# A change to a kernel

A Trainium2 kernel in Tile. Each change is traced through the code before it is run; then its result is given, and at the end why.

## The inputs

From the reference program:

~~~python
D_MODEL = 1024
BATCH = 1
SEQ = 512
DEPTH = 2
CTX_LEN = 256
GRID_W = 64
HEAD_DIM = 64
N_HEADS = D_MODEL // HEAD_DIM
A_GROUPS = N_HEADS // 4
B_HEADS = (N_HEADS - A_GROUPS) // 2
C_HEADS = N_HEADS - A_GROUPS - B_HEADS
A_WIDTH = A_GROUPS * HEAD_DIM
B_WIDTH = B_HEADS * HEAD_DIM
C_WIDTH = C_HEADS * HEAD_DIM
MIX_WIDTH = A_WIDTH + B_WIDTH + C_WIDTH
A_CHUNK = 128
WIN_ROWS = 8
WIN_COLS = 16
C_CHUNK = 64
C_CONV = 3
D_FF = ((8 * D_MODEL + 3 * 256 - 1) // (3 * 256)) * 256
N_MOD = 6
ROPE_BASE = 10000.0
EPS = 1e-6
SPLITS = (A_WIDTH, A_WIDTH,
          B_WIDTH, B_WIDTH, B_WIDTH,
          C_WIDTH, C_WIDTH, C_WIDTH, C_WIDTH,
          4 * C_HEADS)
IN_COLS = sum(SPLITS)
kernel_name = 'hybrid_gmlp_natten_mlstm_dit_block'
_drawn_inputs = setup_inputs
def setup_inputs(seed: int = 0) -> dict:
    key = jax.random.key(seed)
    ks = jax.random.split(key, 24)
    f32 = jnp.float32
    nrm = lambda k, shape, s: jax.random.normal(k, shape, f32) * s
    gate_i = nrm(ks[14], (DEPTH, 2, C_HEADS), 0.1)
    gate_f = jnp.linspace(3.0, 6.0, C_HEADS, dtype=f32) + nrm(ks[15], (DEPTH, 2, C_HEADS), 0.1)
    c_gate_b = jnp.stack([gate_i[:, 0], gate_f[:, 0], gate_i[:, 1], gate_f[:, 1]], axis=1)
    return {
        'x': nrm(ks[0], (BATCH, SEQ, D_MODEL), 1.0),
        'c': nrm(ks[1], (BATCH, D_MODEL), 1.0),
        'ctx': nrm(ks[2], (BATCH, CTX_LEN, D_MODEL), 1.0),
        'c_ctx': nrm(ks[3], (D_MODEL,), 1.0),
        'w_mod': nrm(ks[4], (DEPTH, D_MODEL, N_MOD * D_MODEL), 0.5 * D_MODEL ** -0.5),
        'b_mod': nrm(ks[5], (DEPTH, N_MOD * D_MODEL), 0.02),
        'norm1_g': 1.0 + nrm(ks[6], (DEPTH, D_MODEL), 0.02),
        'w_in': nrm(ks[7], (DEPTH, D_MODEL, IN_COLS), D_MODEL ** -0.5),
        'a_ln_g': 1.0 + nrm(ks[8], (DEPTH, A_GROUPS, HEAD_DIM), 0.02),
        'a_ln_b': nrm(ks[9], (DEPTH, A_GROUPS, HEAD_DIM), 0.02),
        'a_ws': nrm(ks[10], (DEPTH, A_GROUPS, A_CHUNK, A_CHUNK), A_CHUNK ** -0.5),
        'a_bs': 1.0 + nrm(ks[11], (DEPTH, A_GROUPS, A_CHUNK), 0.02),
        'b_rpb': nrm(ks[12], (DEPTH, B_HEADS, 2 * WIN_ROWS - 1, 2 * WIN_COLS - 1), 0.02),
        'c_conv_w': nrm(ks[13], (DEPTH, C_CONV, 2 * C_WIDTH), C_CONV ** -0.5),
        'c_conv_b': nrm(ks[16], (DEPTH, 2 * C_WIDTH), 0.02),
        'c_gate_b': c_gate_b,
        'w_out': nrm(ks[17], (DEPTH, MIX_WIDTH, D_MODEL), MIX_WIDTH ** -0.5),
        'norm2_g': 1.0 + nrm(ks[18], (DEPTH, D_MODEL), 0.02),
        'w_gate': nrm(ks[19], (DEPTH, D_MODEL, D_FF), D_MODEL ** -0.5),
        'w_up': nrm(ks[20], (DEPTH, D_MODEL, D_FF), D_MODEL ** -0.5),
        'w_down': nrm(ks[21], (DEPTH, D_FF, D_MODEL), D_FF ** -0.5),
        'final_g': 1.0 + nrm(ks[22], (D_MODEL,), 0.02),
    }
def setup_inputs(seed=0):
    import zlib
    import numpy as np
    out = dict(_drawn_inputs(seed))
    spreads = {}
    factors = {'a_ln_g': 24.559,
     'a_ln_b': 22.07,
     'a_bs': 23.591,
     'b_rpb': 200.0,
     'norm2_g': 4.895,
     'final_g': 23.353,
     'ctx': 2.739,
     'c_conv_b': 3.986}
    for name, (base, spread) in spreads.items():
        noise = np.random.default_rng([zlib.crc32(name.encode()), seed]).standard_normal(out[name].shape)
        drawn = base * np.exp(spread * noise) if base else spread * noise
        out[name] = __import__('jax').numpy.asarray(drawn.astype(out[name].dtype))
    for name, factor in factors.items():
        out[name] = (out[name] * factor).astype(out[name].dtype)
    return out
~~~

## The kernel

This version passes the check below. Parts that the changes do not touch are left out, as marked.

~~~python
from contextlib import ExitStack
import numpy as np
import concourse.bass as bass
import concourse.tile as tile
from concourse import mybir
from concourse._compat import with_exitstack
F32 = mybir.dt.float32
F32R = mybir.dt.float32r
AF = mybir.ActivationFunctionType
ALU = mybir.AluOpType
AX = mybir.AxisListType
PSUM = bass.MemoryType.PSUM
DRAM = bass.MemoryType.DRAM
D = 1024
KD = 8
NL = 512
NC = 256
EPS = 1e-6
ZU = 780
NSMALL = 48 + 8 + 8 + 18 + 6 + 24 + 8
C_ID, C_ONE, C_SUM, C_COS, C_SIN, C_SEL, NCONST = 0, 128, 129, 131, 643, 1155, 1219
FF_PIECES = [(0, 8), (8, 8), (16, 6)]
FF0_PIECES = [(f, 2) for f in range(0, 22, 2)]
HN = 384
KORD = [0, 2, 4, 6, 1, 3, 5, 7]
XA = (3, 7)
TRAIL = [(7, 1), (7, 1), (4, 2), (4, 2)]
HOLD = 2
FILL_MIX, FILL_FF = 2, 1
ORDERS = (
# ... lines 31 to 38 left out
FWD, BWD = [0, 1, 2, 3, 4, 5], [1, 0, 5, 4, 3, 2]
@with_exitstack
def tile_backbone(ctx: ExitStack, tc: tile.TileContext, A, out):
    nc = tc.nc
    te, ve, ac, gp, sp = nc.tensor, nc.vector, nc.scalar, nc.gpsimd, nc.sync
    const = ctx.enter_context(tc.tile_pool(name="const", bufs=1))
    par = ctx.enter_context(tc.tile_pool(name="par", bufs=1))
    hyp = ctx.enter_context(tc.tile_pool(name="hy", bufs=1))
    wraw = ctx.enter_context(tc.tile_pool(name="wraw", bufs=4))
    whl = ctx.enter_context(tc.tile_pool(name="whl", bufs=3))
    zc = ctx.enter_context(tc.tile_pool(name="zc", bufs=18))
    za = ctx.enter_context(tc.tile_pool(name="za", bufs=7))
    wk = ctx.enter_context(tc.tile_pool(name="wk", bufs=9))
    tok = ctx.enter_context(tc.tile_pool(name="tok", bufs=1))
    st = ctx.enter_context(tc.tile_pool(name="st", bufs=3))
    mm = ctx.enter_context(tc.tile_pool(name="mm", bufs=3, space=PSUM))
    mx = ctx.enter_context(tc.tile_pool(name="mx", bufs=4, space=PSUM))
    md = ctx.enter_context(tc.tile_pool(name="md", bufs=1, space=PSUM))
    drp = ctx.enter_context(tc.tile_pool(name="drp", bufs=1, space=DRAM))
    cst = const.tile([128, C_SEL], F32, name="cst")
# ... lines 59 to 64 left out
    sel = const.tile([128, 64], F32R, name="sel")
    selp = const.tile([128, 2, 6, 64], F32R, name="selp")
    eps_c = const.tile([128, 1], F32, name="eps_c")
    ve.memset(eps_c, EPS)
    def late_consts():
        link(sp.dma_start(out=cst[:, C_COS:C_SEL], in_=A["consts"][:, C_COS:C_SEL]))
        raw = wkt("selraw")[:, 0:64]
        link(sp.dma_start(out=raw, in_=A["consts"][:, C_SEL:NCONST]))
        ve.tensor_copy(out=sel, in_=raw)
        ve.tensor_copy(
            out=selp,
            in_=raw.rearrange("p (d s) -> p d s", d=2)[:, :, 0:6]
            .unsqueeze(3).to_broadcast([128, 2, 6, 64]),
        )
    scr = const.tile([128, 1], F32, name="scr")
    def preload(func, prev=()):
        i = ac.activation(out=scr, in_=eps_c, func=func)
        tc.keep_in_program_order(i)
        for j in prev:
            after(i, j)
    def pst(pool, name="ps"):
        return pool.tile([128, 512], F32, tag="ps", name=name)
    def wkt(name="wk"):
        return wk.tile([128, 512], F32, tag="wk", name=name)
    def small(n, name="sm"):
        return st.tile([128, n], F32, tag="sm%d" % n, name=name)
    def zct(name, dt=F32):
        return zc.tile([128, ZU], dt, tag="z", name=name)
    def zat(name, dt=F32):
        return za.tile([128, 768], dt, tag="z", name=name)
    def split(hi, lo, src):
        ac.activation(out=hi, in_=src, func=AF.Copy)
        ve.tensor_tensor(out=lo, in0=src, in1=hi.bitcast(F32), op=ALU.subtract)
# ... lines 98 to 101 left out
    def link(i):
        if chain[0] is not None:
            after(i, chain[0])
            chain[0] = i
    def wload(src):
        n = src.shape[-1]
        raw = wraw.tile([128, 1024], F32, tag="w", name="wraw")
        link(sp.dma_start(out=raw[:, 0:n], in_=src))
        hi = whl.tile([128, 1024], F32R, tag="whi", name="whi")
        lo = whl.tile([128, 1024], F32R, tag="wlo", name="wlo")
        ac.activation(out=hi[:, 0:n], in_=raw[:, 0:n], func=AF.Copy)
        ve.tensor_tensor(out=lo[:, 0:n], in0=raw[:, 0:n], in1=hi[:, 0:n].bitcast(F32), op=ALU.subtract)
        return hi, lo
    def after(m, prev):
        tc.add_manual_dep(
            m.ins, prev.ins.name,
            mybir.DependencyInfo(mybir.DependencyClass.NoSync, mybir.DependencyReason.DATA), reason="psum group order")
    def dense(w, nk, parts, pool, ncol=128, share=None):
        hi, lo = w
        pss = []
        for i, (_, _, T) in enumerate(parts):
# ... lines 123 to 145 left out
        for _ in range(min(len(fill), fill_rate[0])):
# ... lines 147 to 151 left out
    def mod_tile(l):
        return par.tile([128, 48, 2], F32, tag="modT%d" % l, name="modT")
# ... lines 154 to 156 left out
        first = None
# ... lines 158 to 181 left out
    c_all = const.tile([128, 2, D], F32, name="c_all")
    def mod_steps(l, vs, single=False):
        modT, sm = mods[l], smalls[l]
        nts = {v: 1 if l == 1 and v >= 2 else 2 for v in vs}
        if single:
            items = [(v, i, (t,)) for v in vs for i in range(KD) for t in range(nts[v])]
        else:
            items = [(v, i, range(nts[v])) for v in vs for i in range(KD)]
        def step(v, i, ts):
            raw = wraw.tile([128, D], F32, tag="w", name="wmod")
            (gp if single else sp).dma_start(out=raw, in_=A["w_mod"][l, v, i])
            nt = nts[v]
            for t in ts:
                ve.scalar_tensor_tensor(
                    out=wraw.tile([128, D], F32, tag="w", name="junk") if t < ts[-1] else raw, in0=raw, scalar=1.0, in1=c_all[:, t, :], op0=ALU.mult, op1=ALU.mult,
                    accum_out=modT[:, v * 8 + i, t:t + 1])
            if i == KD - 1 and ts[-1] == nt - 1:
                rows = modT[:, v * 8:v * 8 + 8, 0:nt]
                ve.tensor_tensor(
                    out=rows, in0=rows, in1=sm["bmod"][:, v * 8:v * 8 + 8].unsqueeze(2).to_broadcast([128, 8, nt]), op=ALU.add)
                if v in (1, 4):
                    dst, ng = (a1s[l], sm["n1"]) if v == 1 else (a2s[l], sm["n2"])
                    ve.scalar_tensor_tensor(
                        out=dst[:, :, 0:nt], in0=rows, scalar=1.0, in1=ng.unsqueeze(2).to_broadcast([128, 8, nt]),
                        op0=ALU.add, op1=ALU.mult)
        return [lambda a=a: step(*a) for a in items]
    def load_small(l):
        t = par.tile([128, NSMALL], F32, tag="small%d" % l, name="small")
        link(sp.dma_start(out=t, in_=A["small"][l]))
        o, v = 0, {}
        for n, w in (("bmod", 48), ("n1", 8), ("n2", 8), ("cw", 18), ("cb", 6), ("gb", 24), ("fg", 8)):
            v[n] = t[:, o:o + w]
            o += w
        return v
    class Sumsq:
        def __init__(self, T, eng):
            self.T, self.eng, self.n = T, eng, 0
            self.acc = self.tmp("cs", "sqacc")
        def tmp(self, tag, name):
            if self.T > 390:
                return wkt(name)
            return wk.tile([128, 390], F32, tag=tag, name=name, bufs=2)
        def add(self, xk):
            T, acc = self.T, self.acc
            if self.n == 0:
                ac.activation(out=acc[:, 0:T], in_=xk, func=AF.Square)
            else:
                sq = self.tmp("bias", "sq")
                ac.activation(out=sq[:, 0:T], in_=xk, func=AF.Square)
                (ve if self.n == KD - 1 else self.eng).tensor_tensor(
                    out=acc[:, 0:T], in0=acc[:, 0:T], in1=sq[:, 0:T], op=ALU.add)
            self.n += 1
        def finish(self, tag, bcast=True):
            ps = pst(mx, "msps")
            for i in range(self.T // 128):
                te.matmul(out=ps[:, i:i + 1], lhsT=self.acc[:, i * 128:(i + 1) * 128], rhs=one_col)
            return rms_bc(ps, self.T, tag, bcast)
    def rms_bc(ps, T, tag, bcast=True):
# ... lines 240 to 242 left out
        ve.reciprocal(out=r[:, 0:nt], in_=r[:, 0:nt])
# ... lines 244 to 250 left out
        bc = wkt("rb")[:, 0:T] if T > 390 else wk.tile([128, 390], F32, tag="cs", name="rb", bufs=2)[:, 0:T]
        ac.activation(out=bc, in_=bp[:, 0:T], func=AF.Copy)
        return bc
    def modulate(k, xk, bc, T, hi, lo, a_t, modT, shrow, s, second):
        if second:
            t = wk.tile([128, 390], F32, tag="bias", name="hn", bufs=2)[:, 0:T]
        else:
            t = wkt("hn")[:, 0:T]
        sh = modT[:, shrow * 8 + k, s:s + 1]
        sc = a_t[:, k, s:s + 1]
        ve.scalar_tensor_tensor(out=t, in0=xk, scalar=sc, in1=bc, op0=ALU.mult, op1=ALU.mult)
        ia = ac.activation(out=hi, in_=t, func=AF.Identity, bias=sh)
        iv = ve.scalar_tensor_tensor(out=lo, in0=t, scalar=sh, in1=hi.bitcast(F32), op0=ALU.add, op1=ALU.subtract)
        return ia, iv
    def hy_tiles(lat, ctxp):
        t = {}
        if lat:
            t["lh"] = hyp.tile([128, KD, NL], F32R, tag="lh", name="lh")
            t["ll"] = hyp.tile([128, KD, NL], F32R, tag="ll", name="ll")
        if ctxp:
            t["ch"] = hyp.tile([128, KD, NC], F32R, tag="ch", name="ch")
            t["cl"] = hyp.tile([128, KD, NC], F32R, tag="cl", name="cl")
        return t
    def x_tiles():
        return [(zat if k < 7 else zct)("x%d" % k) for k in range(KD)]
    c_act = zat("c_act")[:, 0:KD * 32].rearrange("p (k s) -> p k s", k=KD)
    gp.memset(c_act, 0.0)
    xd = drp.tile([KD, 128, 768], F32, name="xd")
    x = [zct("x%d" % k) for k in range(KD)]
    c_in = const.tile([128, KD, 2], F32, name="c_in")
    sp.dma_start(out=c_in, in_=A["cond"])
    silu_c = ac.activation(out=c_act[:, :, 0:2], in_=c_in, func=AF.Silu)
    after(ac.activation(out=scr, in_=eps_c, func=AF.Sqrt), silu_c)
    ss = small(6, "ss")
    for toks in ((2, 3, 4, 5), (0, 1)):
        raws = []
        for i in toks:
            if i in (5, 0, 1):
                raw = whl.tile([128, 1024], F32, tag="whi", name="xraw")
            else:
                raw = wraw.tile([128, 1024], F32, tag="w", name="xraw")
# ... lines 292 to 294 left out
            xsq = whl.tile([128, 1024], F32, tag="wlo", name="xsq")
# ... lines 296 to 310 left out
    a1s = [par.tile([128, KD, 2], F32, tag="a1_%d" % l, name="a1") for l in range(2)]
    a2s = [par.tile([128, KD, 2], F32, tag="a2_%d" % l, name="a2") for l in range(2)]
    def norm1_begin(l, h, x, stream, ssq=None):
        s, o, T, m = (("l", 256, NL, 0), ("c", 0, NC, 1))[stream]
        h["b" + s] = rms_bc(ss[:, o // 128:], T, s) if l == 0 else ssq.finish(s)
        h[s + "h"] = hyp.tile([128, KD, T], F32R, tag=s + "h", name=s + "h")
        h[s + "l"] = hyp.tile([128, KD, T], F32R, tag=s + "l", name=s + "l")
    def norm1_k(l, h, x, stream, k):
        s, o, T, m = (("l", 256, NL, 0), ("c", 0, NC, 1))[stream]
        return modulate(k, x[k][:, o:o + T], h["b" + s], T, h[s + "h"][:, k, :], h[s + "l"][:, k, :], a1s[l], mods[l], 0, m, stream)
    def park(l, x):
        o, T = (256, NL) if l else (0, 768)
        return [lambda k=k: sp.dma_start(out=xd[k, :, o:o + T], in_=x[k][:, o:o + T]) for k in range(KD)]
    def finish(x, hf, fg, ssq):
        xo = 256 + 256 * hf
        banks = [[pst(mm if 2 * i + g < 3 else mx, "fps") for g in range(2)] for i in range(2)]
        def flip(k):
            xg = wkt("xg")[:, 0:256]
            ac.activation(out=xg, in_=x[k][:, xo:xo + 256], func=AF.Copy, scale=fg[:, k:k + 1])
            for i in range(2):
                te.transpose(
                    out=banks[i][k // 4][:, (k % 4) * 128:(k % 4 + 1) * 128], in_=xg[:, i * 128:(i + 1) * 128],
                    identity=ident)
# ... lines 334 to 345 left out
    def parts_of(h):
        return ((lambda k: h["lh"][:, k, :], lambda k: h["ll"][:, k, :], NL),
                (lambda k: h["ch"][:, k, :], lambda k: h["cl"][:, k, :], NC))
    def wave(src, specs, res, pre=None, early=False):
        pss = [[pst(mm, "wps") for _ in parts[:1]] + [pst(mx, "wps") for _ in parts[1:]] for parts in specs]
        n = 128 * len(specs)
# ... lines 352 to 371 left out
    def wave_b(l, h):
        pl, pc = parts_of(h)
        return A["win_wave"][l], [[pl, pc], [pl, pc], [pl] if l else [pl, pc]]
# ... lines 375 to 394 left out
    for _ in wv:
# ... lines 396 to 403 left out
    for l in range(2):
        last = l == 1
# ... lines 406 to 414 left out
        def do_mods():
            for f in mixmods:
                f()
                yield
        def tokslice(nm, k, i):
            if i < 2:
                return h["c" + nm][:, k, i * 128:(i + 1) * 128]
            return h["l" + nm][:, k, (i - 2) * 128:(i - 1) * 128]
        def win_block(c0):
            return wload(A["win_blk"][l, c0 // 128])
        def transposes(dst, src, chunks):
            groups = []
            ctxc = [c for c in chunks if c < 2]
            latc = [c for c in chunks if c >= 2]
            for g in (ctxc, latc):
                if not g:
                    continue
                ps = pst(mx, "trps")
                for i, c in enumerate(g):
                    te.transpose(out=ps[:, i * 128:(i + 1) * 128], in_=src(c), identity=ident)
                dst(g, ps)
        bq_t, held_b = [None] * 3, []
        def flush_b():
            while held_b:
                held_b.pop(0)()
        def do_B(p):
# ... lines 441 to 444 left out
                    def pre(k):
                        for stream in (0, 1):
                            norm1_k(l, h, x, stream, k)
# ... lines 448 to 480 left out
            for j in range(2):
                b = wk.tile([128, 390], F32, tag="bias", name="bias", bufs=2)
# ... lines 483 to 487 left out
            def chained():
                prev = [None]
                def mm_(*args, **kw):
                    m = te.matmul(*args, **kw)
                    if prev[0] is not None:
                        after(m, prev[0])
                    prev[0] = m
                return mm_
# ... lines 496 to 554 left out
            def put_mid(m):
                return lambda ops: ve.tensor_copy(
                    out=r3[:, :, 8 + 16 * m:24 + 16 * m], in_=ops[:, 0:128].rearrange("p (r i) -> p r i", r=8))
            def put_edge(ops):
                for e, cc in enumerate((0, 56)):
                    ve.tensor_copy(
                        out=r3[:, :, cc:cc + 8], in_=ops[:, 64 * e:64 * e + 64].rearrange("p (r i) -> p r i", r=8))
            def put_ctx(i):
                return lambda ops: ve.tensor_copy(out=res[:, 128 * i:128 * i + 128], in_=ops[:, 0:128])
# ... lines 564 to 596 left out
        R = {}
        def do_Crows():
# ... lines 599 to 612 left out
            ve.tensor_tensor(out=f64v, in0=f64v, in1=fa, op=ALU.subtract)
            def to_rows(src, name):
                t = zct(name)
                for g, (c0, n) in enumerate(((0, 4), (4, 2))):
                    ps = pst(mx, "rowps")
                    for c in range(n):
                        te.transpose(out=ps[0:64, c * 128:(c + 1) * 128], in_=src[:, c0 + c, :], identity=ident)
                    ac.activation(out=t[0:64, c0 * 128:(c0 + n) * 128], in_=ps[0:64, 0:n * 128], func=AF.Copy)
                return t
# ... lines 622 to 626 left out
            mst = tok.tile([64, 6], F32, tag="mst", name="mst")
            gp.memset(mst, 0.0)
            mla = tok.tile([64, 6], F32, tag="mla", name="mla")
            gp.memset(mla, 0.0)
            def seg(t, d, c):
                if d == 0:
                    return t[0:6, c * 128:(c + 1) * 128]
                e = c * 128 - 1
                return t[32:38, c * 128 + 127:(e if e >= 0 else None):-1]
            def lastc(t, d, c):
                return t[0:6, c * 128 + 127:c * 128 + 128] if d == 0 else t[32:38, c * 128:c * 128 + 1]
# ... lines 638 to 672 left out
            apr = tok.tile([64, 6], F32, tag="apr", name="apr")
            ve.tensor_tensor(out=apr, in0=mst, in1=mla, op=ALU.subtract)
            ac.activation(out=apr, in_=apr, func=AF.Exp)
            def hl_rows(r, name):
                t = zct(name, F32R)
                ac.activation(out=t[0:64, 0:768], in_=r[0:64, 0:768], func=AF.Copy)
                ve.tensor_tensor(out=t[64:128, 0:768], in0=r[0:64, 0:768], in1=t[0:64, 0:768].bitcast(F32), op=ALU.subtract)
                return t
            mhl = hl_rows(rM, "mhl")
            whlr = hl_rows(rW, "whlr")
            def to_tok(r, name):
                t = tok.tile([128, 6, 12], F32, tag=name, name=name)
                ps = pst(mx, "tokps")
                for c in range(6):
                    te.transpose(out=ps[:, c * 64:(c + 1) * 64], in_=r[0:64, c * 128:(c + 1) * 128], identity=ident[0:64, 0:64])
                ac.activation(
                    out=t.rearrange("p c (d r) -> p c d r", d=2),
                    in_=ps[:, 0:384].rearrange("p (c d r) -> p c d r", c=6, d=2)[:, :, :, 0:6], func=AF.Copy)
                return t
# ... lines 692 to 695 left out
            apb = tok.tile([128, 6, 6], F32, tag="apb", name="apb")
# ... lines 697 to 723 left out
        def do_C(p):
# ... lines 725 to 765 left out
            for d, order in enumerate((FWD, BWD)):
# ... lines 767 to 781 left out
                cs = wk.tile([128, 390], F32, tag="cs", name="cs", bufs=2)
# ... lines 783 to 818 left out
                prev = None
                def acc(j, c, hf, lhsT, rhs, start, stop):
                    nonlocal prev
                    m = te.matmul(
                        out=banks[j][64 * hf:64 * hf + 64, c * 65:(c + 1) * 65], lhsT=lhsT, rhs=rhs,
                        start=start, stop=stop, skip_group_check=True)
                    if prev is not None:
                        after(m, prev)
                    prev = m
# ... lines 828 to 932 left out
        def do_o():
            for p in range(3):
                w = win_block(2816 + 128 * p)
                o_u = zat("og")
                for ps, (o, T) in zip(dense(w, KD, latc, mm), lat_off):
                    ac.activation(out=o_u[:, o:o + T], in_=ps, func=AF.Tanh, scale=0.5)
                og.append(o_u)
                yield
# ... lines 941 to 957 left out
        if last:
            groups = [("l", 0, 256, 0), ("l", 256, 256, 0)]
            yA = (hyp.tile([128, KD, NC], F32R, tag="ch", name="yAh"), hyp.tile([128, KD, NC], F32R, tag="cl", name="yAl"))
            yB = [[zct("yB", F32R) for _ in range(3)] for _ in range(2)]
            def yv(g, k, w):
                if g[1] == 0:
                    return yA[w][:, k, :]
                return yB[w][k // 3][:, (k % 3) * 256:(k % 3 + 1) * 256]
# ... lines 966 to 968 left out
            def yv(g, k, w):
                return yt[g[0] + "hl"[w]][:, k, :]
        def goff(g):
            return g[1] + (256 if g[0] == "l" else 0)
        def put_y(k, src, mul):
            for g in groups:
                hi, lo = yv(g, k, 0), yv(g, k, 1)
                s = src[:, goff(g):goff(g) + g[2]]
                if mul == 1.0:
                    split(hi, lo, s)
                else:
                    ac.activation(out=hi, in_=s, func=AF.Copy, scale=mul)
                    ve.scalar_tensor_tensor(out=lo, in0=s, scalar=mul, in1=hi.bitcast(F32), op0=ALU.mult, op1=ALU.subtract)
# ... lines 982 to 984 left out
            def fin(g, ps, p=p):
                o, n = g[0] * 128, len(g) * 128
                ve.scalar_tensor_tensor(
                    out=og[p][:, o:o + n], in0=og[p][:, o:o + n], scalar=1.0, in1=ps[:, 0:n], op0=ALU.add, op1=ALU.mult)
# ... lines 989 to 998 left out
        def hpart(t, g):
            s, o, T, _ = g
            return (lambda k: t[s + "h"][:, k, o:o + T], lambda k: t[s + "l"][:, k, o:o + T], T)
        def xsl(k, g):
            o = g[1] + (256 if g[0] == "l" else 0)
            return x[k][:, o:o + g[2]]
        whole = [("l", 0, NL, 0)] if last else groups
        def resid(pss, k, row, gs):
            for ps, g in zip(pss, gs):
                xs = xsl(k, g)
                ve.scalar_tensor_tensor(
                    out=xs, in0=ps, scalar=modT[:, row * 8 + k, g[3]:g[3] + 1], in1=xs, op0=ALU.mult, op1=ALU.add)
        h2 = {}
        def lagged(load, nk, part, row, done, tr, pos, eng=gp, between=None):
            ga, gb = groups
            ssq = [Sumsq(g[2], eng) for g in groups]
            held = {}
            def go(k, w, gi, pool):
                g = groups[gi]
                resid(dense(w, nk, [part(g)], pool), k, row, [g])
                ssq[gi].add(xsl(k, g))
            for k in range(KD):
                w = load(k)
                go(k, w, 0, mm)
                if k < KD - tr:
                    go(k, w, 1, md)
                elif k >= KD - HOLD:
                    held[k] = w
            if pos == 0:
                done(ga, ssq[0])
            rest = sorted(held) + [k for k in range(KD - tr, KD) if k not in held]
            for n, k in enumerate(rest):
                go(k, held.pop(k) if k in held else load(k), 1, (md, mx)[n % 2])
                if n == pos - 1:
                    done(ga, ssq[0])
                if between is not None:
                    between()
            done(gb, ssq[1])
        def norm2(g, ssq):
            s, o, T, m = g
            if o == 0:
                for c_ in "hl":
                    h2[s + c_] = hyp.tile([128, KD, NL if s == "l" else NC], F32R, tag=s + c_, name="h2" + s + c_)
            bc = ssq.finish(s if not last else "lc"[o // 256])
            def step(k):
                modulate(k, xsl(k, g), bc, T, h2[s + "h"][:, k, o:o + T], h2[s + "l"][:, k, o:o + T], a2s[l], modT, 3, m, g is groups[1])
            steps2.append(step)
        steps2 = []
        O, hf = {}, []
        def norm2_seven(g, ssq):
            s, o, T, m = g
            n = 10 if m == 0 else 5
            th = hyp.tile([128, n, HN], F32R, tag=s + "h", name="o" + s + "h")
            tl = hyp.tile([128, n, HN], F32R, tag=s + "l", name="o" + s + "l")
# ... lines 1053 to 1056 left out
            def step(k):
                v = hf[k][:, 512 * m:512 * m + T]
                ve.scalar_tensor_tensor(
                    out=v, in0=xsl(k, g), scalar=a2s[l][:, k, m:m + 1], in1=bc, op0=ALU.mult, op1=ALU.mult)
                ac.activation(out=v, in_=v, func=AF.Identity, bias=modT[:, 3 * 8 + k, m:m + 1])
                if m == 0:
                    split(th[:, k, :], tl[:, k, :], hf[k][:, 0:HN])
                    O["B%d1" % (1 + k % 2), k // 2] = (th[:, k, :], tl[:, k, :])
            steps2.extend(lambda k=k: step(k) for k in range(KD))
        def some_steps(n):
            for _ in range(min(n, len(steps2))):
                steps2.pop(0)()
        n1, n2 = slice(0, HN), slice(HN, 2 * HN)
        tsum = {}
        def token_sums(j):
            e, o = hf[2 * j], hf[2 * j + 1]
            t, t2 = tsum[j] = [zct("t") for _ in range(2)]
            ve.tensor_tensor(out=t[:, n1], in0=e[:, n2], in1=e[:, n1], op=ALU.subtract)
            ve.tensor_tensor(out=t[:, n2], in0=o[:, n2], in1=t[:, n1], op=ALU.subtract)
            ve.tensor_tensor(out=t2[:, n1], in0=o[:, n2], in1=e[:, n2], op=ALU.subtract)
            ve.tensor_tensor(out=t2[:, n2], in0=o[:, n1], in1=t[:, n2], op=ALU.subtract)
        def operands(j, which):
            (lh_, ll_), (ch_, cl_) = O["l"], O["c"]
            for ops, t in zip((("T1", "T2"), ("T3", "T4")), tsum[j]):
                if ops[0] != which:
                    continue
                if j == 3 and which == "T3":
                    o3 = zct("o3", F32R)
                    split(o3[:, n1], o3[:, n2], t[:, n1])
                    O["T3", j] = (o3[:, n1], o3[:, n2])
                    split(ch_[:, 4, :], cl_[:, 4, :], t[:, n2])
                    O["T4", j] = (ch_[:, 4, :], cl_[:, 4, :])
                    continue
                if j == 0 and ops[0] == "T1":
                    hi, lo = [u[:, 8:10, :].rearrange("p a b -> p (a b)") for u in (lh_, ll_)]
                else:
                    hi, lo = [zct(nm, F32R)[:, 0:2 * HN] for nm in ("oh", "ol")]
                split(hi, lo, t[:, 0:2 * HN])
                for i, nm in enumerate(ops):
                    q = slice(i * HN, (i + 1) * HN)
                    O[nm, j] = (hi[:, q], lo[:, q])
            if which == "T3":
                split(ch_[:, j, :], cl_[:, j, :], hf[2 * j + 1][:, n2])
                O["B22", j] = (ch_[:, j, :], cl_[:, j, :])
        PROD = {"P1": ("B11", 0), "P2": ("B21", 512), "P6": ("T2", 0), "P5": ("T1", 512),
                "P7": ("T3", 0), "P4": ("T4", 512), "P3": ("B22", 0)}
        pin, store = [None], {}
        def tiles(pr):
            if pr not in store:
                store[pr] = [[zct(nm, F32R) for _ in range(2)] for nm in ("gh", "gl")]
            return store[pr]
        class Unit:
            def __init__(self, up, pr, g):
                self.up, self.pr, self.g = up, pr, g
                self.w = {}
            def load(self):
                self.a, self.b = [wraw.tile([128, 1024], F32, tag="w", name="wraw") for _ in range(2)]
                for t, f in ((self.a, 2 * self.pr), (self.b, 2 * self.pr + 1)):
                    sp.dma_start(out=t, in_=A["w_seven"][self.up, f])
            def split_w(self, keys, srcs):
                hi = whl.tile([128, 1024], F32R, tag="whi", name="whi")
                lo = whl.tile([128, 1024], F32R, tag="wlo", name="wlo")
                c = 0
                for src in srcs:
                    n = src.shape[-1]
                    split(hi[:, c:c + n], lo[:, c:c + n], src)
                    c += n
                for kk in keys:
                    self.w[kk] = (hi, lo)
            def w1(self):
                self.load()
                self.split_w(("P1", "P2"), [self.a])
            def sums(self):
                a, b = self.a, self.b
                self.s1, self.s2 = wkt("s1"), wkt("s2")
                ve.tensor_tensor(out=self.s1, in0=b[:, 0:512], in1=b[:, 512:1024], op=ALU.add)
                ve.tensor_tensor(out=self.s2, in0=self.s1, in1=a[:, 0:512], op=ALU.subtract)
                ve.tensor_tensor(out=b[:, 0:512], in0=a[:, 0:512], in1=b[:, 0:512], op=ALU.subtract)
            def w2(self):
                self.split_w(("P6", "P5"), [self.s2, self.s1])
            def w3(self):
                self.split_w(("P7", "P4"), [self.b])
            def w4(self):
                s4 = self.a[:, 512:1024]
                ve.tensor_tensor(out=s4, in0=s4, in1=self.s2, op=ALU.subtract)
                self.split_w(("P3",), [s4])
            def prod(self, nm, ps, js=range(4), start=True):
                op, c0 = PROD[nm]
                hi, lo = self.w[nm]
                for j in js:
                    c = slice(c0 + 128 * j, c0 + 128 * j + 128)
                    for wi, (wt, wh) in enumerate(((hi, 0), (hi, 1), (lo, 0))):
                        m = te.matmul(
                            out=ps[:, 0:HN], lhsT=wt[:, c], rhs=O[op, j][wh], start=(start and j == 0 and wi == 0),
                            stop=(j == 3 and wi == 2), skip_group_check=True)
                        if pin[0] is not None:
                            after(m, pin[0])
                            pin[0] = None
                pin[0] = m
                last_pe[0] = m
            def spot(self, q):
                if q not in self.g:
                    self.g[q] = wkt("gate")[:, 0:HN]
                return self.g[q]
            def snap(self, ps, q, tag):
                if tag is not None and (self.up or q == 0):
                    d = wk.tile([128, 390], F32, tag=tag, name="sn", bufs=2)[:, 0:HN]
                else:
                    d = wkt("sn")[:, 0:HN] if self.up else self.spot(q)
                ac.activation(out=d, in_=ps[:, 0:HN], func=AF.Copy)
                return d
            def put(self, q, d, ps):
                g = self.spot(q)
                if d is not None:
                    ve.tensor_tensor(out=d if self.up else g, in0=d, in1=ps[:, 0:HN], op=ALU.add)
                if not self.up:
                    ac.activation(out=g, in_=ps[:, 0:HN] if d is None else g, func=AF.Silu)
                    return
                ve.tensor_tensor(out=g, in0=g, in1=ps[:, 0:HN] if d is None else d, op=ALU.mult)
                th, tl = [t[q // 2][:, (q % 2) * HN:(q % 2) * HN + HN] for t in tiles(self.pr)]
                split(th, tl, g)
            def banks1(self):
                self.X, self.Y = pst(mm, "X"), pst(mx, "Y")
            def snap1(self):
                self.d1 = self.snap(self.X, 0, "cs")
            def fin1(self):
                self.put(0, self.d1, self.Y)
            def snap2(self):
                self.d2 = self.snap(self.X, 1, "bias")
            def snap5(self):
                self.d5 = self.snap(self.Z, 3, None)
            def fin22(self):
                self.put(3, self.d5, self.X)
            def stage1(self):
                self.w1()
                self.banks1()
                self.prod("P1", self.X)
                self.snap1()
                self.prod("P2", self.Y)
            def stage2a(self):
                self.prod("P6", self.X, start=False)
                self.snap2()
                self.Z = pst(mx, "Z")
                self.prod("P5", self.Z)
                self.snap5()
            def stage2b(self):
                self.w3()
                self.prod("P7", self.X, start=False)
                self.fin22()
            def stage3(self):
                self.w4()
                self.prod("P4", self.X, start=False)
                self.put(2, None, self.X)
                self.prod("P3", self.Z, start=False)
                self.put(1, self.d2, self.Z)
        def feed(n):
            for _ in range(min(n, len(fill))):
                fill.pop(0)()
        def ffn_seven():
            pairs = [p for f0, nf in FF0_PIECES for p in range(f0 // 2, (f0 + nf) // 2)]
            units = []
            for pr in pairs:
                g = {}
                units += [Unit(0, pr, g), Unit(1, pr, g)]
            def down(pi):
                f0, nf = FF0_PIECES[pi]
                gh, gl = [], []
                for pr in range(f0 // 2, (f0 + nf) // 2):
                    gh += store[pr][0]
                    gl += store[pr][1]
                def gpart(g):
                    o, T = (0, 512) if g[0] == "l" else (512, 256)
                    return (lambda k: gh[k][:, o:o + T], lambda k: gl[k][:, o:o + T], T)
                cache = {}
                def dload(k):
                    if k // 4 not in cache:
                        cache[k // 4] = wload(A["w_dn0_%d" % pi][k // 4])
                    c = (k % 4) * nf * 128
                    return [t[:, c:c + nf * 128] for t in cache[k // 4]]
                return nf, gpart, dload
            u0, u1 = units[:2]
            for u in (u0, u1):
                u.w1()
                u.banks1()
            for u in (u0, u1):
                u.sums()
            some_steps(KD)
            for j in range(4):
                for u in (u0, u1):
                    u.prod("P1", u.X, [j])
                if j == 3:
                    for u in (u0, u1):
                        u.snap1()
                for u in (u0, u1):
                    u.prod("P2", u.Y, [j])
            token_sums(0)
            for u in (u0, u1):
                u.w2()
                u.Z = pst(mx, "Z")
            for j in range(4):
                if j < 3:
                    token_sums(j + 1)
                operands(j, "T1")
                if j:
                    operands(j - 1, "T3")
                for nm, at in (("P6", "X"), ("P5", "Z")):
                    for u in (u0, u1):
                        u.prod(nm, getattr(u, at), [j], start=(nm == "P5"))
            operands(3, "T3")
            for u in (u0, u1):
                u.fin1()
                u.snap2()
            for u in (u0, u1):
                u.snap5()
            for u in (u0, u1):
                u.w3()
                u.prod("P7", u.X, start=False)
                u.fin22()
            units[2].stage1()
            u0.stage3()
            u1.stage3()
            units[2].sums()
            units[2].w2()
# ... lines 1280 to 1282 left out
            for pi in range(len(FF0_PIECES)):
                nf = FF0_PIECES[pi][1]
                if pi:
                    for i in range(nf):
# ... lines 1287 to 1292 left out
                        if nxt is not None:
                            nxt.stage1()
                            nxt.sums()
                            nxt.w2()
                        u.stage3()
                        if nxt is not None:
                            nxt.fin1()
                    if nxt is not None:
                        nxt.stage2a()
# ... lines 1302 to 1310 left out
                else:
                    feed(len(fill))
                    def done(g, ssq):
                        norm1_begin(1, h_next, x, groups.index(g), ssq)
                    preload(AF.Sqrt)
                    lagged(dload, nf, gpart, 5, done, *TRAIL[1], eng=gp)
        preload(AF.Sqrt, tabled)
        fill.extend(mod_steps(l, (3, 4) if last else (5,)))
        fill_rate[0] = 1
        lagged(lambda k: wload(A["w_out"][l, k]), KD,
               lambda g: (lambda k: yv(g, k, 0), lambda k: yv(g, k, 1), g[2]), 2, norm2 if last else norm2_seven,
               *TRAIL[2 * l], between=None if last else lambda: some_steps(2))
        h_next = {}
        if not last:
            feed(len(fill))
            fill.extend(mod_steps(1, range(3), True))
            fill_rate[0] = 0
            some_steps(KD if len(steps2) > KD else 0)
            pin[0] = None
            ffn_seven()
            continue
        hp2 = [hpart(h2, g) for g in groups]
        feed(len(fill))
# ... lines 1334 to 1336 left out
        for pi, (f0, nf) in enumerate(FF_PIECES):
# ... lines 1338 to 1342 left out
            for fi in range(nf):
# ... lines 1344 to 1365 left out
                gl.append(tl)
            def gpart(g):
                o, T = g[1] + (256 if g[0] == "l" else 0), g[2]
                return (lambda k: gh[k][:, o:o + T], lambda k: gl[k][:, o:o + T], T)
            def dload(k):
                return wload(A["w_down%d" % pi][l, k])
            if pi < len(FF_PIECES) - 1:
                for k in range(KD):
                    resid(dense(dload(k), nf, [gpart(g) for g in whole], mm if k % 2 == 0 else mx), k, 5, whole)
            else:
                def done(g, ssq):
                    if last:
                        finish(x, groups.index(g), sm["fg"], ssq)
                    else:
                        norm1_begin(1, h_next, x, groups.index(g), ssq)
# ... lines 1381 to 1390 left out
        pos = (tt // 64 if d < 32 else tt % 64).astype(np.float32)
# ... lines 1392 to 1400 left out
def _bias_layout(b_rpb):
    L, H = b_rpb.shape[:2]
# ... lines 1403 to 1422 left out
def _feat(a, n):
    return np.swapaxes(a.reshape(a.shape[:-1] + (n, 128)), -1, -2)
def layout(inputs):
    I = {k: np.asarray(v) for k, v in inputs.items()}
    L = 2
# ... lines 1428 to 1439 left out
    def blocks(w):
        return w.reshape(L, w.shape[1] // 128, 128, w.shape[2] // 128, 128).transpose(0, 3, 2, 1, 4).reshape(
            L, w.shape[2] // 128, 128, w.shape[1])
    def ksplit(w, nk):
        n = w.shape[1] // (128 * nk)
        return w.reshape(L, n, nk, 128, w.shape[2]).transpose(0, 1, 3, 2, 4).reshape(L, n, 128, nk * w.shape[2])
# ... lines 1446 to 1462 left out
def kernel(**inputs):
# ... lines 1464 to 1467 left out
    aps = {
        k: nc.dram_tensor("in_" + k, a.shape, mybir.dt.from_np(a.dtype), kind="ExternalInput").ap()
        for k, a in arrays.items()
    }
    out = nc.dram_tensor("out_0", (1, NL, D), F32, kind="ExternalOutput").ap()
# ... lines 1473 to 1477 left out
~~~

## The check

Each version is built for the chip and then run in the instruction-level simulator with its race detector on. The run must end, and the outputs must be finite and agree with the reference within bounds. A version can fail by a data race, a semaphore race, a deadlock, NaN or inf, wrong values, a read of memory that it has not written, or a refusal by the build. The simulator fills memory that was never written with NaN and refuses most reads of bytes that still belong to an earlier tile. Tile gives a tile its slot at its first write; tiles of one tag take their slots in the order in which the code first writes them, while other ready work may be reordered; a deadlock over slots is found when the kernel is built.

## Change 1, to the kernel above

~~~diff
--- before.py
+++ after.py
@@ -1009,7 +1009,7 @@
                 ve.scalar_tensor_tensor(
                     out=xs, in0=ps, scalar=modT[:, row * 8 + k, g[3]:g[3] + 1], in1=xs, op0=ALU.mult, op1=ALU.add)
         h2 = {}
-        def lagged(load, nk, part, row, done, tr, pos, eng=gp, between=None):
+        def lagged(load, nk, part, row, done, tr, pos, eng=gp, between=None, ahead=None):
             ga, gb = groups
             ssq = [Sumsq(g[2], eng) for g in groups]
             held = {}
@@ -1027,12 +1027,18 @@
             if pos == 0:
                 done(ga, ssq[0])
             rest = sorted(held) + [k for k in range(KD - tr, KD) if k not in held]
+            nxt = None
             for n, k in enumerate(rest):
-                go(k, held.pop(k) if k in held else load(k), 1, (md, mx)[n % 2])
+                go(k, held.pop(k) if k in held else nxt or load(k), 1, (md, mx)[n % 2])
+                nxt = None
                 if n == pos - 1:
                     done(ga, ssq[0])
                 if between is not None:
+                    if n + 1 < len(rest) and rest[n + 1] not in held:
+                        nxt = load(rest[n + 1])
                     between()
+            if ahead is not None:
+                ahead()
             done(gb, ssq[1])
         def norm2(g, ssq):
             s, o, T, m = g
@@ -1068,36 +1074,45 @@
                 steps2.pop(0)()
         n1, n2 = slice(0, HN), slice(HN, 2 * HN)
         tsum = {}
-        def token_sums(j):
+        def pair_tile(wide):
+            if wide:
+                t = zct("t")
+                return [t[:, n1], t[:, n2]], [t[:, 0:2 * HN]]
+            t = [wkt("t")[:, 0:HN] for _ in range(2)]
+            return t, t
+        def round_off(names, j, srcs, dst):
+            hi, lo = dst
+            c = 0
+            for src in srcs:
+                q = slice(c, c + src.shape[-1])
+                split(hi[:, q], lo[:, q], src)
+                c += src.shape[-1]
+            for i, nm in enumerate(names):
+                q = slice(i * HN, (i + 1) * HN)
+                O[nm, j] = (hi[:, q], lo[:, q])
+        def out_pair():
+            return [zct(nm, F32R)[:, 0:2 * HN] for nm in ("oh", "ol")]
+        def sums_12(j):
             e, o = hf[2 * j], hf[2 * j + 1]
-            t, t2 = tsum[j] = [zct("t") for _ in range(2)]
-            ve.tensor_tensor(out=t[:, n1], in0=e[:, n2], in1=e[:, n1], op=ALU.subtract)
-            ve.tensor_tensor(out=t[:, n2], in0=o[:, n2], in1=t[:, n1], op=ALU.subtract)
-            ve.tensor_tensor(out=t2[:, n1], in0=o[:, n2], in1=e[:, n2], op=ALU.subtract)
-            ve.tensor_tensor(out=t2[:, n2], in0=o[:, n1], in1=t[:, n2], op=ALU.subtract)
-        def operands(j, which):
-            (lh_, ll_), (ch_, cl_) = O["l"], O["c"]
-            for ops, t in zip((("T1", "T2"), ("T3", "T4")), tsum[j]):
-                if ops[0] != which:
-                    continue
-                if j == 3 and which == "T3":
-                    o3 = zct("o3", F32R)
-                    split(o3[:, n1], o3[:, n2], t[:, n1])
-                    O["T3", j] = (o3[:, n1], o3[:, n2])
-                    split(ch_[:, 4, :], cl_[:, 4, :], t[:, n2])
-                    O["T4", j] = (ch_[:, 4, :], cl_[:, 4, :])
-                    continue
-                if j == 0 and ops[0] == "T1":
-                    hi, lo = [u[:, 8:10, :].rearrange("p a b -> p (a b)") for u in (lh_, ll_)]
-                else:
-                    hi, lo = [zct(nm, F32R)[:, 0:2 * HN] for nm in ("oh", "ol")]
-                split(hi, lo, t[:, 0:2 * HN])
-                for i, nm in enumerate(ops):
-                    q = slice(i * HN, (i + 1) * HN)
-                    O[nm, j] = (hi[:, q], lo[:, q])
-            if which == "T3":
-                split(ch_[:, j, :], cl_[:, j, :], hf[2 * j + 1][:, n2])
-                O["B22", j] = (ch_[:, j, :], cl_[:, j, :])
+            t, _ = tsum[j] = pair_tile(j < 3)
+            ve.tensor_tensor(out=t[0], in0=e[:, n2], in1=e[:, n1], op=ALU.subtract)
+            ve.tensor_tensor(out=t[1], in0=o[:, n2], in1=t[0], op=ALU.subtract)
+        def operands_12(j):
+            dst = [O["l"][w][:, 8:10, :].rearrange("p a b -> p (a b)") for w in (0, 1)] if j == 0 else out_pair()
+            round_off(("T1", "T2"), j, tsum[j][1], dst)
+        def operands_34(j):
+            e, o = hf[2 * j], hf[2 * j + 1]
+            ch_, cl_ = O["c"]
+            t, srcs = pair_tile(j > 0)
+            ve.tensor_tensor(out=t[0], in0=o[:, n2], in1=e[:, n2], op=ALU.subtract)
+            ve.tensor_tensor(out=t[1], in0=o[:, n1], in1=tsum[j][0][1], op=ALU.subtract)
+            if j == 3:
+                o3 = zct("o3", F32R)
+                round_off(("T3",), j, [t[0]], (o3[:, n1], o3[:, n2]))
+                round_off(("T4",), j, [t[1]], (ch_[:, 4, :], cl_[:, 4, :]))
+            else:
+                round_off(("T3", "T4"), j, srcs, out_pair())
+            round_off(("B22",), j, [o[:, n2]], (ch_[:, j, :], cl_[:, j, :]))
         PROD = {"P1": ("B11", 0), "P2": ("B21", 512), "P6": ("T2", 0), "P5": ("T1", 512),
                 "P7": ("T3", 0), "P4": ("T4", 512), "P3": ("B22", 0)}
         pin, store = [None], {}
@@ -1128,18 +1143,17 @@
                 self.split_w(("P1", "P2"), [self.a])
             def sums(self):
                 a, b = self.a, self.b
-                self.s1, self.s2 = wkt("s1"), wkt("s2")
+                self.s1, self.s2, self.s4 = wkt("s1"), wkt("s2"), wkt("s4")
                 ve.tensor_tensor(out=self.s1, in0=b[:, 0:512], in1=b[:, 512:1024], op=ALU.add)
                 ve.tensor_tensor(out=self.s2, in0=self.s1, in1=a[:, 0:512], op=ALU.subtract)
                 ve.tensor_tensor(out=b[:, 0:512], in0=a[:, 0:512], in1=b[:, 0:512], op=ALU.subtract)
+                ve.tensor_tensor(out=self.s4, in0=a[:, 512:1024], in1=self.s2, op=ALU.subtract)
             def w2(self):
                 self.split_w(("P6", "P5"), [self.s2, self.s1])
             def w3(self):
                 self.split_w(("P7", "P4"), [self.b])
             def w4(self):
-                s4 = self.a[:, 512:1024]
-                ve.tensor_tensor(out=s4, in0=s4, in1=self.s2, op=ALU.subtract)
-                self.split_w(("P3",), [s4])
+                self.split_w(("P3",), [self.s4])
             def prod(self, nm, ps, js=range(4), start=True):
                 op, c0 = PROD[nm]
                 hi, lo = self.w[nm]
@@ -1203,21 +1217,35 @@
                 self.w3()
                 self.prod("P7", self.X, start=False)
                 self.fin22()
-            def stage3(self):
+            def stage3(self, z_first=False):
                 self.w4()
-                self.prod("P4", self.X, start=False)
-                self.put(2, None, self.X)
-                self.prod("P3", self.Z, start=False)
-                self.put(1, self.d2, self.Z)
+                for z in (z_first, not z_first):
+                    if z:
+                        self.prod("P3", self.Z, start=False)
+                        self.put(1, self.d2, self.Z)
+                    else:
+                        self.prod("P4", self.X, start=False)
+                        self.put(2, None, self.X)
         def feed(n):
             for _ in range(min(n, len(fill))):
                 fill.pop(0)()
+        units, first = [], []
+        def unit_ahead():
+            for pr in range(11):
+                g = {}
+                units.extend([Unit(0, pr, g), Unit(1, pr, g)])
+            first.extend(units[:2])
+            for u in first:
+                u.w1()
+                u.banks1()
+            for u in first:
+                u.sums()
+            some_steps(KD)
+            pin[0] = None
+            for nm, at in (("P1", "X"), ("P2", "Y")):
+                for u in first:
+                    u.prod(nm, getattr(u, at), [0])
         def ffn_seven():
-            pairs = [p for f0, nf in FF0_PIECES for p in range(f0 // 2, (f0 + nf) // 2)]
-            units = []
-            for pr in pairs:
-                g = {}
-                units += [Unit(0, pr, g), Unit(1, pr, g)]
             def down(pi):
                 f0, nf = FF0_PIECES[pi]
                 gh, gl = [], []
@@ -1234,45 +1262,43 @@
                     c = (k % 4) * nf * 128
                     return [t[:, c:c + nf * 128] for t in cache[k // 4]]
                 return nf, gpart, dload
-            u0, u1 = units[:2]
-            for u in (u0, u1):
-                u.w1()
-                u.banks1()
-            for u in (u0, u1):
-                u.sums()
-            some_steps(KD)
-            for j in range(4):
-                for u in (u0, u1):
+            u0, u1 = first
+            some_steps(2)
+            sums_12(0)
+            for j in range(1, 4):
+                for u in first:
                     u.prod("P1", u.X, [j])
                 if j == 3:
-                    for u in (u0, u1):
+                    for u in first:
                         u.snap1()
-                for u in (u0, u1):
+                for u in first:
                     u.prod("P2", u.Y, [j])
-            token_sums(0)
-            for u in (u0, u1):
+            for u in first:
                 u.w2()
                 u.Z = pst(mx, "Z")
             for j in range(4):
                 if j < 3:
-                    token_sums(j + 1)
-                operands(j, "T1")
-                if j:
-                    operands(j - 1, "T3")
+                    some_steps(2)
+                    sums_12(j + 1)
+                operands_12(j)
                 for nm, at in (("P6", "X"), ("P5", "Z")):
-                    for u in (u0, u1):
+                    for u in first:
                         u.prod(nm, getattr(u, at), [j], start=(nm == "P5"))
-            operands(3, "T3")
-            for u in (u0, u1):
-                u.fin1()
-                u.snap2()
-            for u in (u0, u1):
-                u.snap5()
-            for u in (u0, u1):
+            for j in range(4):
+                operands_34(j)
+                if j == 1:
+                    u0.fin1()
+                    for u in first:
+                        u.snap2()
+                    for u in first:
+                        u.snap5()
+            u1.fin1()
+            for u in first:
                 u.w3()
+            units[2].stage1()
+            for u in first:
                 u.prod("P7", u.X, start=False)
                 u.fin22()
-            units[2].stage1()
             u0.stage3()
             u1.stage3()
             units[2].sums()
@@ -1294,7 +1320,7 @@
                             nxt.stage1()
                             nxt.sums()
                             nxt.w2()
-                        u.stage3()
+                        u.stage3(nxt is None)
                         if nxt is not None:
                             nxt.fin1()
                     if nxt is not None:
@@ -1313,20 +1339,18 @@
                     def done(g, ssq):
                         norm1_begin(1, h_next, x, groups.index(g), ssq)
                     preload(AF.Sqrt)
-                    lagged(dload, nf, gpart, 5, done, *TRAIL[1], eng=gp)
+                    lagged(dload, nf, gpart, 5, done, *TRAIL[1], eng=ve)
         preload(AF.Sqrt, tabled)
         fill.extend(mod_steps(l, (3, 4) if last else (5,)))
         fill_rate[0] = 1
         lagged(lambda k: wload(A["w_out"][l, k]), KD,
                lambda g: (lambda k: yv(g, k, 0), lambda k: yv(g, k, 1), g[2]), 2, norm2 if last else norm2_seven,
-               *TRAIL[2 * l], between=None if last else lambda: some_steps(2))
+               *TRAIL[2 * l], between=None if last else lambda: some_steps(2), ahead=None if last else unit_ahead)
         h_next = {}
         if not last:
             feed(len(fill))
             fill.extend(mod_steps(1, range(3), True))
             fill_rate[0] = 0
-            some_steps(KD if len(steps2) > KD else 0)
-            pin[0] = None
             ffn_seven()
             continue
         hp2 = [hpart(h2, g) for g in groups]
~~~

### Trace

1. The diff, in order.
- `lagged` gains `ahead`, and `nxt`, a one-ahead weight load (tags `w`, `whi`, `wlo`).
- `token_sums`/`operands` become `pair_tile`, `round_off`, `out_pair`, `sums_12`, `operands_12` and `operands_34` (zc tag `z`, 18 slots; `wk`, 9 slots; the tail of `O["l"]`, and `O["c"]`).
- `Unit.sums` makes a third `wk` tile, `s4`; `w4` only splits it.
- `stage3` may run P3 before P4.
- `unit_ahead` starts two units inside `lagged`, before `done(gb, ...)`.
- `ffn_seven` interleaves norm steps with products and moves P7 after `units[2].stage1()`.
- The last `lagged` of layer 0 uses `eng=ve`. The `some_steps` and `pin` reset before `ffn_seven` are removed.

2. `nxt`, with TRAIL (7,1). The k loop holds w6 and w7, so `rest = [6,7,1,2,3,4,5]`. At n=0, rest[1]=7 is in `held`, so nothing is loaded. At n=1, 7 has been popped and `nxt = load(1)`; n=2 consumes it, and n=5 loads 5 for n=6. `nxt or load(k)` sees a non-empty tuple. `whi` holds at most w7 and w1 of 3 slots there. With `between` None no preload happens.

3. Does P1 `[0]` in `unit_ahead` read operands already written? `done(ga)` at n=0 appends 8 steps; `between` pops 2 at each of n=0..3, so all 8 are gone before `ahead()`. Step k=0 sets `O["B11",0]` and k=1 sets `O["B21",0]`, both for m==0. Later B entries exist too. The `some_steps(KD)` there finds an empty list. Closed.

4. The ctx steps: `done(gb)` appends 8 with m=1. `some_steps(2)` precedes `sums_12(0)`, and each of the three later pairs comes before `sums_12(j+1)`, so hf[2j] and hf[2j+1] are complete before their `n2` halves are read. 2+6=8, none left over.

5. Algebra. `sums_12`: t0 = e2-e1, t1 = o2-t0. `operands_34`: o2-e2 and o1-t1, with `tsum[j][0][1]` being t1. These equal the old four expressions. For j=0 the T1/T2 pair goes to `[:, 8:10, :]`, 768 columns. T3 of j=3 goes to `o3`, T4 to row 4, B22 to row j. For j=3 `pair_tile(False)` returns two 384-wide sources, and `round_off` fills 0:384 and 384:768. `s4 = a[:,512:1024]-s2` keeps its value, since `sums` changes only `b`.

6. zc slots. Where hf and x live is left out. Final operands take 6+6+1=13, gh/gl take 4, so one x tile fills 18; this suits x as `x_tiles` and hf as eight zct. On that assumption the start is 9. t(0): 10. t(1): 11. t(2) and operands_12(1): 14. operands_12(2): 16. operands_12(3): 18, full. `operands_34(0)` takes its temporaries from `wk`; its two subtractions end t(0) and hf[0], freeing two, and oh/ol take them: 18. Then B22 frees hf[1]: 17. j=1: t makes 18; t(1) and hf[2] go, oh/ol come, then t and hf[3] go: 16. j=2: t 17, down to 15, oh/ol 17, down to 15. j=3: t and o3 make 17, ending at 14. `u1.fin1` adds 4: 18. It fits exactly, and no release needs a later zct tile.

7. wk slots. `unit_ahead`: 3+3=6. rb of the latent group ends with the first 8 steps. After both `w2`: 2 (the s4s). `sums_12(3)`: 4. `operands_34(0)`: 5 briefly, then 3, since the first of `sums_12(3)`'s two ends with `operands_12(3)`. gate0, gate1, gate3 and u1's `sn`: 7, or 9 while the two temporaries of `operands_34(0)` still live. Does that block? 9 just fit, and their release needs only `round_off`, whose zct slots step 6 supplies, so any wait there would end. Steady state, up=0 with its partner next: s4, gates 0,1,3 plus three sums is 7.

8. Tag `cs` has 2 slots. The ctx `rb` (T=256) is a `cs` tile read by all m=1 steps, and steps 3..8 are now written after `snap1` of u0 and u1, which need two `cs` tiles. Is this a cycle? u0.d1 takes the slot of the ended `sqacc`; u1.d1 must wait for `rb`. The remaining steps read x, `bc` and hf and write hf in place: no new tile, no read of d1, no PE product. They can move ahead of the blocked ACT copy, and `rb` is then released. u1.P6 waits for that copy, but the steps wait on no P6. No printed `preload` sits between them. The wait is finite.

9. PSUM. `banks1` twice holds 2 of 3 mm and 2 of 4 mx. `done(gb)` then needs `msps` and whatever `rms_bc` takes from mx; its lines are partly left out, and two slots remain. Later Y and Z of both units fill mx. `units[2].Y` needs `u0.Y`, released by `u0.fin1`, which does not need P7. `units[2].X` is the third mm. Each bank gets one start at j==0, wi==0; P1 `[1..3]` continue without start in an untouched bank, so accumulation is kept as the Trainium skill's PSUM page requires.

10. `whi`: u0.w1, u1.w1 and u0.w2 fill 3. u1.w2 takes u0.w1's after P2. u0.w3 follows u1's P2, u1.w3 follows u0's P5, and `units[2].w1` follows u1's P5. u0.w4 needs `units[2]`'s P2, which `pin` puts before u0.P7; u1.w4 needs u0.P4. Every waited product is earlier in the pin chain.

11. `w` has 4: a,b for both units. The a tiles end after `sums`; the b tiles last until `w3`. If `feed(len(fill))` still finds layer-0 items, raw and junk need two slots, and two are free. `w3` for both precedes the loads of `units[2]`. No cycle.

12. `stage3(True)`: `for z in (True, False)` runs P3 on Z, then P4 on X. The P4 weights come from `w3` and stay live; d2 and the gate quarters are separate. `eng=ve` adds SBUF tiles on VectorE, a legal form. hyp tag `lh` is reused only after group l's dense calls, and `ch` only after the last ctx dense, since `done(gb)` stays last.

13. Weighing. No printed line gives a wrong operand, a missing start or an unwritten read; Tile orders the tile accesses. The riskiest access is u1's `snap1` into the slot of ctx `rb`; it closes because the m=1 steps write in place and need no slot. Next is the zc count of exactly 18. What remains open is mx use in `rms_bc` and hf placement, both left out. The forecast is a pass.

Verdict before the run: it passes the check (chance of passing: 80 in 100).

### Result

The version passed the check.

## Why change 1 passed

A near version deadlocked:

~~~text
DeadlockException: Deadlock detected!
Tile t_5060 (needed by I-5061, InstTensorTensor from kernel.py::1107) is waiting for a slot of tag 'z' of pool 'zc' (bufs=18); all of that tag's slots are held by gh_5048, gl_5050, hf_4559, hf_4560, hf_4561, hf_4562, oh_4962, oh_4986, oh_5002, oh_5024, oh_5035, ol_4963, ol_4987, ol_5003, ol_5025, ol_5036, t_4959, x7_4166.
Tile wmod_5376 (needed by I-5377, InstDMACopy from kernel.py::192) is waiting for a slot of tag 'w' of pool 'wraw' (bufs=4); all of that tag's slots are held by wraw_5087, wraw_5088, wraw_5265, wraw_5338.
[cut]
~~~

From that version to this one:

~~~diff
--- before.py
+++ after.py
@@ -1288,9 +1288,10 @@
                 operands_34(j)
                 if j == 1:
+                    u0.fin1()
                     for u in first:
-                        u.fin1()
                         u.snap2()
                     for u in first:
                         u.snap5()
+            u1.fin1()
             for u in first:
                 u.w3()
~~~

The tightest place is tag `z` of pool `zc`, 18 slots. After `operands_34(1)` the live tiles are x7, `t` of `sums_12(2)`, hf[4] to hf[7] and five `oh`/`ol` pairs: 1+1+4+10 = 16. `operands_34(2)` needs one more `t` before it can release anything. Here only `u0.fin1()` stands at `j == 1`; with `up` 0, `put` returns before `tiles(...)`, so it takes no `zc` slot, and `t` is the 17th. `u1.fin1()` follows the loop.

The near version ran `u.fin1()` for both units at `j == 1`. `u1.fin1()` first writes one `gh` and one `gl`, making 18. The message lists exactly those: gh_5048, gl_5050, four hf, five oh, five ol, t_4959, x7_4166, with t_5060 waiting. The `gh`/`gl` tiles last until the down product and the `oh`/`ol` until later units' products. The hf tiles and the old `t` last until `operands_34(2)` and `operands_34(3)`, which stand behind t_5060. The wmod wait on `wraw` is likely a consequence.

The rule, from the checker's stated behaviour: a slot is taken at first write, in written order per tag. After the loop 14 are live; `u1.fin1()` makes 16 and `u1.fin22()` 18. Nothing reaches a chip from the near version.

The trace in hindsight. The forecast was right. Step 6 decided it: its 16 after j=1 and 17 at j=2 match the message's holders plus one `t`.

Step 6, "`u1.fin1` adds 4: 18", is false: with q=0, `t[q // 2]` writes one `gh` and one `gl`, so it adds 2, giving 16; `fin22` with q=3 adds the other 2, giving 18. Step 6, "t and o3 make 17", is false by its own releases: 15, `t` 16, hf[6] freed 15, `o3` 16. It also never says that the place of `u1.fin1()` is what keeps 17 possible; the last step ranks `snap1` higher.

Steps 6 and 9 rested on left-out lines: hf placement and `rms_bc`. The pass settles both doubts for the build; the holder list shows four hf in `zc`.

To carry over. When a change moves a call that first writes long-lived tiles into a loop drawing on the same tag, count the live slots at that point from first writes, not from `tile()` calls, and check that the next temporary still fits before anything can be released.
